# A change to a kernel

A Trainium2 kernel in Tile. Each change is traced through the code before it is run; then its result is given, and at the end why.

## The inputs

From the reference program:

~~~python
D_MODEL = 1024
BATCH = 1
SEQ = 512
DEPTH = 1
SSD_EXPAND = 2
D_INNER = SSD_EXPAND * D_MODEL
SSD_HEAD_DIM = 64
SSD_HEADS = D_INNER // SSD_HEAD_DIM
SSD_GROUPS = 4
SSD_HEADS_PER_GROUP = SSD_HEADS // SSD_GROUPS
D_STATE = 128
D_CONV = 5
SSD_CHUNK = 128
CONV_DIM = D_INNER + 2 * SSD_GROUPS * D_STATE
NORM_EPS = 1e-5
ATTN_HEAD_DIM = 64
DIL_PATTERNS = ((128, 1), (512, 4), (2048, 16))
N_PATTERNS = len(DIL_PATTERNS)
HEADS_PER_PATTERN = 4
ATTN_HEADS = N_PATTERNS * HEADS_PER_PATTERN
ATTN_WIDTH = ATTN_HEADS * ATTN_HEAD_DIM
ATTN_OUT_WIDTH = HEADS_PER_PATTERN * ATTN_HEAD_DIM
D_FF = 4 * D_MODEL
N_BRANCHES = 2
IN_SPLITS = (D_INNER, CONV_DIM, SSD_HEADS, SSD_HEADS, ATTN_WIDTH, ATTN_WIDTH, ATTN_WIDTH, N_BRANCHES * D_MODEL)
IN_COLS = sum(IN_SPLITS)
kernel_name = "hybrid_ssd_dilated_attn_gated_deepnorm"
_drawn_inputs = setup_inputs
def setup_inputs(seed: int = 0) -> dict:
    key = jax.random.key(seed)
    ks = jax.random.split(key, 24)
    beta = (8.0 * DEPTH) ** -0.25
    nrm = lambda k, shape: jax.random.normal(k, shape, dtype=jnp.float32)
    def dt_bias(k):
        dt = jnp.exp(jax.random.uniform(k, (SSD_HEADS,), minval=math.log(1e-3), maxval=math.log(1e-1)))
        return dt + jnp.log(-jnp.expm1(-dt))
    return {
        "x": nrm(ks[0], (BATCH, SEQ, D_MODEL)),
        "w_in": nrm(ks[1], (D_MODEL, IN_COLS)) * D_MODEL ** -0.5,
        "b_gate": 0.02 * nrm(ks[2], (N_BRANCHES * D_MODEL,)),
        "conv_w": nrm(ks[3], (D_CONV, CONV_DIM)) * D_CONV ** -0.5,
        "conv_b": 0.02 * nrm(ks[4], (CONV_DIM,)),
        "dt_bias_f": dt_bias(ks[5]),
        "dt_bias_b": dt_bias(ks[6]),
        "a_log_f": jnp.log(jax.random.uniform(ks[7], (SSD_HEADS,), minval=1.0, maxval=16.0)),
        "a_log_b": jnp.log(jax.random.uniform(ks[8], (SSD_HEADS,), minval=1.0, maxval=16.0)),
        "d_skip": 1.0 + 0.1 * nrm(ks[9], (SSD_HEADS,)),
        "ssd_norm_w": 1.0 + 0.1 * nrm(ks[10], (D_INNER,)),
        "w_proj_ssd": nrm(ks[11], (D_INNER, D_MODEL)) * D_INNER ** -0.5 * beta,
        "w_proj_attn": nrm(ks[12], (ATTN_OUT_WIDTH, D_MODEL)) * ATTN_OUT_WIDTH ** -0.5 * beta,
        "w_out": nrm(ks[13], (D_MODEL, D_MODEL)) * D_MODEL ** -0.5 * beta,
        "ln1_g": 1.0 + 0.1 * nrm(ks[14], (D_MODEL,)),
        "ln1_b": 0.02 * nrm(ks[15], (D_MODEL,)),
        "w_up": nrm(ks[16], (D_MODEL, D_FF)) * D_MODEL ** -0.5 * beta,
        "w_down": nrm(ks[17], (D_FF, D_MODEL)) * D_FF ** -0.5 * beta,
        "ln2_g": 1.0 + 0.1 * nrm(ks[18], (D_MODEL,)),
        "ln2_b": 0.02 * nrm(ks[19], (D_MODEL,)),
    }
def setup_inputs(seed=0):
    import zlib
    import numpy as np
    out = dict(_drawn_inputs(seed))
    spreads = {}
    factors = {'b_gate': 8.0,
     'conv_b': 8.0,
     'd_skip': 6.31,
     'ssd_norm_w': 3.61,
     'ln1_b': 2.86,
     'ln2_b': 2.859}
    for name, (base, spread) in spreads.items():
        noise = np.random.default_rng([zlib.crc32(name.encode()), seed]).standard_normal(out[name].shape)
        drawn = base * np.exp(spread * noise) if base else spread * noise
        out[name] = __import__('jax').numpy.asarray(drawn.astype(out[name].dtype))
    for name, factor in factors.items():
        out[name] = (out[name] * factor).astype(out[name].dtype)
    return out
~~~

## The kernel

This version passes the check below. Parts that the changes do not touch are left out, as marked.

~~~python
import math
from contextlib import ExitStack
import numpy as np
import concourse.bass as bass
import concourse.tile as tile
from concourse import mybir
from concourse._compat import with_exitstack
F32 = mybir.dt.float32
F32R = mybir.dt.float32r
AF = mybir.ActivationFunctionType
ALU = mybir.AluOpType
AX = mybir.AxisListType
P = 128
S = 512
D = 1024
KT = D // P
NCH = S // P
HEADS = 32
GROUPS = 4
HD = 64
EPS = 1e-5
ALPHA = 2.0 ** 0.25
NEG = -1e30
NU = 2
UP_ORDER = [range(8), [4, 5, 6, 7, 0, 1, 2, 3]]
DN_ORDER = [6, 7, 4, 5]
QT = 1.36
CS = 3
WARM = 9
PRIO = 100
TAIL = 4
VC = 416
QT = 1.36
QUOTA = [4, 4, 5, 15]
V_CW, V_CB, V_BG, V_DSK, V_NW = 0, 120, 144, 160, 176
def f32(ap):
    return ap.bitcast(F32)
@with_exitstack
def hybrid_layer_kernel(ctx: ExitStack, tc: tile.TileContext, t: dict, out: bass.AP):
    nc = tc.nc
    act, dve, pool, pe, dma = nc.scalar, nc.vector, nc.gpsimd, nc.tensor, nc.sync
    const = ctx.enter_context(tc.tile_pool(name="const", bufs=1))
    wp = ctx.enter_context(tc.tile_pool(name="wp", bufs=2))
    dram = ctx.enter_context(tc.tile_pool(name="dram", bufs=1, space=bass.MemoryType.DRAM))
    ident = const.tile([P, P], F32, name="ident")
    epsv = const.tile([P, 32], F32, name="epsv")
    pool.memset(epsv[:, 0:1], 4.0 * EPS)
    pool.memset(epsv[:, 1:2], EPS)
    dr_acr = dram.tile([64, S], F32, name="dr_acr")
    dr_ear = dram.tile([64, S], F32, name="dr_ear")
    dr_qk = dram.tile([12, P, S], F32, name="dr_qk")
    dr_v = dram.tile([S, 768], F32, name="dr_v")
    dr_gate = dram.tile([16, P, S], F32, name="dr_gate")
    dr_st = dram.tile([S, 8], F32, name="dr_st")
    dr_w0 = dram.tile([S, 4], F32, name="dr_w0")
    fillers = [("q", j) for j in range(6)] + [("k", j) for j in range(6)] + [("g", j) for j in range(16)]
    def col_tile(kind, j):
        base = {"z": 0, "x": 16, "B": 32, "C": 36, "q": 40, "k": 46, "g": 52}[kind]
        return t["w_in"][base + j]
    class Stream:
        def __init__(self):
            self.srcs, self.raw, self.hl, self.n, self.end = [], {}, {}, 0, None
        def add(self, ap, width=1024, hold=None):
            self.srcs.append((ap, width, hold))
        def load(self, i):
            if i < len(self.srcs) and i not in self.raw and (self.end is None or i < self.end):
                ap, width, hold = self.srcs[i]
                r = wp.tile([P, 1024], F32, name=f"wraw{i}", tag="wraw", bufs=3)
                self.raw[i] = r
                if i > 1:
                    dma.dma_start(r[:, :width], ap)
                else:
                    act.dma_start(r[:, :512], ap[:, :512])
        def load_rest(self, i):
            dma.dma_start(self.raw[i][:, 512:], self.srcs[i][0][:, 512:])
        def prep(self, i):
            if i < len(self.srcs) and i not in self.hl and (self.end is None or i < self.end):
# ... lines 78 to 82 left out
                if hold:
                    h = held[hold[0]].tile([P, 1024], F32R, name=f"wh{i}", tag=f"h{hold[1]}", bufs=1)
                    l = held[hold[0]].tile([P, 1024], F32R, name=f"wl{i}", tag=f"l{hold[1]}", bufs=1)
                else:
                    h = wp.tile([P, 1024], F32R, name=f"wh{i}", tag="wh", bufs=2)
                    l = wp.tile([P, 1024], F32R, name=f"wl{i}", tag="wl", bufs=2)
                with tc.high_priority(PRIO):
                    a = act.copy(h[:, :width], r[:, :width])
                    v = dve.tensor_sub(l[:, :width], r[:, :width], f32(h[:, :width]))
# ... lines 92 to 95 left out
        def halves(self, i):
            h = wp.tile([P, 1024], F32R, name=f"wh{i}", tag="wh", bufs=2)
            l = wp.tile([P, 1024], F32R, name=f"wl{i}", tag="wl", bufs=2)
            self.hl[i] = (h, l)
            return h, l, self.raw[i]
        def get(self, ahead=1):
            i = self.n
            self.n += 1
            self.prep(i)
            for j in range(i, i + 4):
                self.load(j)
            for j in range(i + 1, i + 1 + ahead):
                self.prep(j)
            return self.hl.pop(i)
    held = {}
    ws = Stream()
    pinned = {}
    def pin(key, ins):
        if key in pinned:
            tc.add_manual_dep(ins.ins, pinned[key], mybir.DependencyInfo(mybir.DependencyClass.NoSync, mybir.DependencyReason.DATA), reason="order")
        pinned[key] = ins.ins.name
        return ins
    def on_act(fn, *args, **kw):
        with tc.high_priority(PRIO):
            return pin("a", fn(*args, **kw))
    def on_dve(fn, *args, **kw):
        with tc.high_priority(PRIO):
            return pin("v", fn(*args, **kw))
    def quarters(ps, wh, wl, rs, late="w", first=True, last=True):
# ... lines 125 to 136 left out
    def mm3(ps, ls, rs, first=True, last=True, check=True):
        n = len(ls)
        for i, ((lh, ll), (rh, rl)) in enumerate(zip(ls, rs)):
            pe.matmul(ps, lh, rh, start=(first and i == 0), stop=False, skip_group_check=not check)
            pe.matmul(ps, lh, rl, start=False, stop=False, skip_group_check=not check)
            ins = pe.matmul(ps, ll, rh, start=False, stop=(last and i == n - 1), skip_group_check=not check)
        return ins
    edge = ctx.enter_context(tc.tile_pool(name="edge", bufs=1, side="right"))
    edge.tile([P, 56], F32, name="edge")
    vq_ctx = ExitStack()
    vq = vq_ctx.enter_context(tc.tile_pool(name="vq", bufs=1, side="right"))
    ps_ctx = ExitStack()
    psp = ps_ctx.enter_context(tc.tile_pool(name="psp", bufs=2, space=bass.MemoryType.PSUM))
    def ps_tile(tag, name, bufs):
        return psp.tile([P, 512], F32, name=name, tag=tag, bufs=bufs)
    pa = ExitStack()
    cp = pa.enter_context(tc.tile_pool(name="cp", bufs=1))
    tri = cp.tile([P, 5, P], F32, name="tri")
    vec = cp.tile([P, 192], F32, name="vec")
    dtv = cp.tile([P, P], F32, name="dtv", tag="dtv", bufs=1)
    t_le, t_ge, t_gt, t_lt, ones = (tri[:, i, :] for i in range(5))
    xp = pa.enter_context(tc.tile_pool(name="xp", bufs=1))
    se = pa.enter_context(tc.tile_pool(name="se", bufs=2))
    class Work:
        late = None
        def tile(self, shape, dt, name, tag, bufs):
            home = se if tag in ("sq", "x", "acc", "B", "C") else self.late
            return home.tile(shape, dt, name=name, tag=tag, bufs=bufs)
# ... lines 165 to 168 left out
    for g in range(GROUPS):
# ... lines 170 to 178 left out
        while light or conv:
            if light and (not conv or (na - len(light)) * (nb + 1) <= (nb - len(conv) + 1) * (na - 1)):
                seq.append(light.pop(0))
            else:
                seq.append(conv.pop(0))
        mix.append(seq)
    for k, j in plan0 + mix[0] + mix[1] + mix[2] + mix[3]:
        ws.add(col_tile(k, j))
    xh = [xp.tile([P, S], F32R, name=f"xh{k}") for k in range(KT)]
    xl = [xp.tile([P, S], F32R, name=f"xl{k}") for k in range(KT)]
    xs_hl = list(zip(xh, xl))
    warm = sp.tile([P, S], mybir.dt.bfloat16, name="warm", tag="sq", bufs=2)
    dve.memset(warm, 0.0)
    ps_w = ps_tile("tp", "ps_warm", 3)
    for _ in range(WARM):
        pe.matmul(ps_w, warm[:, :P], warm, start=True, stop=True)
    xr = vq.tile([P, KT, S], F32, name="xr")
# ... lines 196 to 206 left out
    for i, c in ((0, 0), (0, 1), (1, 1), (1, 0)):
        wvq[i, c] = vq.tile([P, 4, VC], F32, name=f"wv{i}{c}")
# ... lines 209 to 214 left out
    tok = cp.tile([P, NCH, P], F32, name="tok")
    acr = cp.tile([P, NCH, 64], F32, name="acr")
    wdec = cp.tile([P, NCH, 64], F32, name="wdec")
    etot = cp.tile([P, NCH, 64], F32, name="etot")
    def first_tiles():
        FH, SH = slice(0, 512), slice(512, 1024)
        bh, bl, br = ws.halves(0)
        ch_, cl, cr = ws.halves(1)
        def x_sub(k):
            on_dve(dve.tensor_sub, xl[k], xr[:, k, :], f32(xh[k]))
        def low(l, r, h, cs):
            on_dve(dve.tensor_sub, l[:, cs], r[:, cs], f32(h[:, cs]))
# ... lines 227 to 239 left out
        for k in range(4, KT):
            on_act(act.copy, xh[k], xr[:, k, :])
            x_sub(k)
            if k == 4:
                low(cl, cr, ch_, SH)
        two = [(kind, ps_tile("mm", f"ps_{kind}0", 3), ws.get(0)) for kind in "BC"]
        steps = [(0, xh, 0), (0, xl, 0)]
        for k in range(1, KT):
            steps += [(0, xh, k), (1, xh, k - 1), (0, xl, k)]
        steps.append((1, xh, KT - 1))
        for n, (wx, xx, k) in enumerate(steps):
            for kind, ps, w in two:
                pe.matmul(ps, w[wx][:, k * P:(k + 1) * P], xx[k], start=(n == 0), stop=(n == len(steps) - 1))
        return two
    def v_dt_stage(two):
        LO, HI = slice(0, 256), slice(256, 512)
# ... lines 256 to 266 left out
        def w_high(p):
            h = vq.tile([P, 4, VC], F32R, name=f"vh{p}", tag="vh", bufs=2)
            l = vq.tile([P, 4, VC], F32R, name=f"vl{p}", tag="vl", bufs=2)
            wops[p] = h, l
            on_act(act.copy, h, w_of[p])
        def w_low(p):
            h, l = wops[p]
            on_dve(dve.tensor_sub, l, w_of[p], f32(h))
        def a_high(p):
            sa = aops[p] = vq.tile([P, 2, 4, 256], F32R, name=f"vs{p}", tag="vs", bufs=3)
            on_act(act.copy, sa[:, 0], a_of[p])
        def a_low(p):
            sa = aops[p]
            on_dve(dve.tensor_sub, sa[:, 1], a_of[p], f32(sa[:, 0]))
        def product(p):
# ... lines 282 to 298 left out
            vo[p] = vq.tile([P, 2, VC], F32, name=f"vo{p}", tag="vo", bufs=3)
        def save(p, q):
            name, row, col, sign = outs[p]
            on_act(act.activation, vo[p][:, q, :], chain[name][q][:, :VC], AF.Copy, scale=sign)
            if q:
                n = min(768, (col + 1) * VC) - col * VC
                dst = dr_v[row * 256:(row + 1) * 256, col * VC:col * VC + n].rearrange("(q p) n -> p q n", p=P)
                if p in (6, 7, 2):
                    pool.dma_start(dst, vo[p][:, :, :n], accum_op=ALU.add)
                else:
                    dma.dma_start(dst, vo[p][:, :, :n])
        def dt_add(p):
            row = outs[p][1]
            part = xb[:, row * 2:row * 2 + 2, :]
            other = part if p in (6, 7) else dtv[:, 0:64].unsqueeze(1).to_broadcast([P, 2, 64])
            on_dve(dve.tensor_add, part, vo[p][:, :, VC - 64:], other)
        def conv_part(kind, ps, ci):
            dst = sp.tile([P, S], F32, name=f"{kind}0", tag=kind, bufs=8 if kind == "x" else 2)
            fm[kind, 0] = dst
            acc = sp.tile([P, S], F32, name=f"acc{ci}", tag="acc", bufs=2)
            w = lambda k: vec[:, V_CW + ci * 5 + k:V_CW + ci * 5 + k + 1]
            def start():
                on_act(act.activation, acc, ps, AF.Identity, bias=vec[:, V_CB + ci:V_CB + ci + 1], scale=w(2))
            def taps(lo, hi):
                for k, (o0, o1, i0, i1) in ((0, (2, S, 0, S - 2)), (1, (1, S, 0, S - 1)), (3, (0, S - 1, 1, S)), (4, (0, S - 2, 2, S)))[lo:hi]:
                    on_dve(dve.scalar_tensor_tensor, acc[:, o0:o1], ps[:, i0:i1], w(k), acc[:, o0:o1], op0=ALU.mult, op1=ALU.add)
            def tanh():
                on_act(act.activation, dst, acc, AF.Tanh)
            def end():
                on_dve(dve.scalar_tensor_tensor, dst, dst, 1.0, acc, op0=ALU.add, op1=ALU.mult)
            return start, taps, tanh, end
        x0 = vq.tile([P, 2, 4, 256], F32R, name="vs0", tag="vs", bufs=3)
# ... lines 331 to 334 left out
        ws.hl[2] = x0h, x0l
        wx = ws.get(0)
        ps_x0 = ps_tile("mm", "ps_x0", 3)
        for _ in quarters(ps_x0, *wx, xs_hl):
            pass
        (b_start, b_taps, b_tanh, b_end), (c_start, c_taps, c_tanh, c_end) = [conv_part(kind, ps, 16 if kind == "B" else 20) for kind, ps, w in two]
        w_high(1)
# ... lines 342 to 423 left out
    def cumsum_stage():
# ... lines 425 to 442 left out
        rows = sp.tile([64, S], F32, name="rows", tag="xw", bufs=1)
        act.copy(rows, pr[:64, :])
        dma.dma_start(dr_acr, rows)
        erows = sp.tile([64, S], F32, name="erows", tag="xwh", bufs=2)
# ... lines 447 to 449 left out
    def conv_silu(ps, ci, dst):
        w = lambda k: vec[:, V_CW + ci * 5 + k:V_CW + ci * 5 + k + 1]
        acc = sp.tile([P, S], F32, name=f"acc{ci}", tag="acc", bufs=2)
        act.activation(acc, ps, AF.Identity, bias=vec[:, V_CB + ci:V_CB + ci + 1], scale=w(2))
        for k, (o0, o1, i0, i1) in ((0, (2, S, 0, S - 2)), (1, (1, S, 0, S - 1)), (3, (0, S - 1, 1, S)), (4, (0, S - 2, 2, S))):
            dve.scalar_tensor_tensor(acc[:, o0:o1], ps[:, i0:i1], w(k), acc[:, o0:o1], op0=ALU.mult, op1=ALU.add)
        act.activation(dst, acc, AF.Tanh)
        dve.scalar_tensor_tensor(dst, dst, 1.0, acc, op0=ALU.add, op1=ALU.mult)
    def tile_task(kind, j):
        wh, wl = ws.get()
        ps = ps_tile("mm", f"ps_{kind}{j}", 3)
        yield from quarters(ps, wh, wl, xs_hl)
        evict(kind, j, ps)
        yield QT
    def evict(kind, j, ps):
        if kind == "x":
            dst = sp.tile([P, S], F32, name=f"x{j}", tag="x", bufs=8)
            conv_silu(ps, j, dst)
            fm["x", j] = dst
        elif kind in "BC":
            dst = sp.tile([P, S], F32, name=f"{kind}{j}", tag=kind, bufs=2)
# ... lines 471 to 476 left out
        elif kind == "g":
            st = xp.tile([P, S], F32, name=f"g{j}", tag="stage", bufs=2)
            act.activation(st, ps, AF.Tanh, scale=0.5, bias=vec[:, V_BG + j:V_BG + j + 1])
            dma.dma_start(dr_gate[j], st)
        else:
            st = xp.tile([P, S], F32, name=f"{kind}{j}", tag="stage", bufs=2)
# ... lines 483 to 489 left out
    def bg(seq):
        for k, j in seq:
            yield from tile_task(k, j)
# ... lines 493 to 497 left out
    def square_split(g):
        sqh = sp.tile([P, S], F32R, name=f"sqh{g}", tag="xw", bufs=1)
        sql = sp.tile([P, S], F32R, name=f"sql{g}", tag="G2", bufs=1)
        act.copy(sqh, tail[g])
        dve.tensor_sub(sql, tail[g], f32(sqh))
        if not onesr:
            onesr.append(cp.tile([P, P], F32R, name="onesr", tag="dtv", bufs=1))
            act.copy(onesr[0], ones)
        sq_hl[g] = sqh, sql
    def norm(g):
        ps = ps_tile("tp", f"ps_ms{g}", 3)
        for i, sq in enumerate(sq_hl.pop(g)):
            pe.matmul(ps, onesr[0], sq, start=(i == 0), stop=(i == 1))
        rr = sp.tile([P, S], F32, name=f"rr{g}", tag="sq", bufs=2)
        act.activation(rr, ps, AF.Ln, bias=epsv[:, 0:1], scale=1.0 / 512.0)
        act.activation(rr, rr, AF.Exp, scale=-0.5)
        for j in range(4 * g, 4 * g + 4):
            dve.scalar_tensor_tensor(ys[j], ys[j], vec[:, V_NW + j:V_NW + j + 1], rr, op0=ALU.mult, op1=ALU.mult)
    def y_out(ys_):
        pys = []
        for n, (g, pr, xt, ms, sqs) in enumerate(ys_):
            py = ps_tile(*(("y", f"ps_y{4 * g + pr}", 2) if n < 2 else ("tp", f"ps_y{4 * g + pr}", 3)))
            for c in range(NCH):
                for hh in range(2):
                    hs = slice((pr * 2 + hh) * HD, (pr * 2 + hh + 1) * HD)
                    pe.matmul(py[hh * HD:(hh + 1) * HD, ch(c)], xt[c][:, hs], ms[hh][:, ch(c)], start=True, stop=True)
            pys.append(py)
        for (g, pr, xt, ms, sqs), py in zip(ys_, pys):
            j = 4 * g + pr
            dve.tensor_add(fm["x", j], fm["x", j], py)
    def gate(ys_):
        for g, pr, xt, ms, sqs in ys_:
            j = 4 * g + pr
            dve.tensor_mul(ys[j], ys[j], fm["x", j])
            sq = sp.tile([P, S], F32, name=f"sq{j}", tag="sq", bufs=2)
            act.activation(sq, ys[j], AF.Square)
            if pr:
                dve.tensor_add(sq, sq, sqs[-1])
            sqs.append(sq)
            tail[g] = sq
    late = [None]
    rows_of, be_of = {}, {}
    def load_rows(h):
        if h < HEADS:
            for d in range(2):
                rows_of[h, d] = sp.tile([P, S], F32, name=f"bc{h}_{d}", tag="bc", bufs=4)
                dma.dma_start(rows_of[h, d], dr_acr[d * 32 + h:d * 32 + h + 1, :].to_broadcast([P, S]))
    def load_be(j):
        if j < 16:
            be_of[j] = sp.tile([P, 2, S], F32, name=f"be{j}", tag="be", bufs=2)
            for hh in range(2):
                dma.dma_start(be_of[j][hh * HD:(hh + 1) * HD], dr_ear.rearrange("(d h) s -> h d s", d=2)[2 * j + hh:2 * j + hh + 1].to_broadcast([HD, 2, S]))
    def ssd(g):
        xs = [fm["x", 4 * g + j] for j in range(4)]
        B, C = fm["B", g], fm["C", g]
# ... lines 553 to 555 left out
        bth = sp.tile([P, S], F32R, name=f"bth{g}", tag="bth", bufs=1)
        btl = sp.tile([P, S], F32R, name=f"btl{g}", tag="btl", bufs=1)
# ... lines 558 to 563 left out
        for i, m in enumerate((t_le, t_ge)):
            cbm = sp.tile([P, NCH, P], F32, name=f"cb{i}_{g}", tag=f"cb{i}", bufs=1)
            dve.tensor_mul(cbm, ps.rearrange("p (c l) -> p c l", c=NCH), m.unsqueeze(1).to_broadcast([P, NCH, P]))
            cb.append(cbm)
        yield 3.0 if g else 10.0
        if late[0]:
# ... lines 570 to 572 left out
        for c0 in range(0, NCH, 2):
# ... lines 574 to 577 left out
            for ps, c in zip(pss, (c0, c0 + 1)):
                xtok = sp.tile([P, S], F32, name=f"xt{g}_{c}", tag="xt", bufs=4)
                act.copy(xtok, ps)
                xt.append(xtok)
            yield 2.0
        bc = lambda ap: ap.unsqueeze(2).to_broadcast([P, 8, HD])
# ... lines 584 to 586 left out
        def weigh(i, d, c):
            hs = slice(d * 32 + g * 8, d * 32 + g * 8 + 8)
            xw = sp.tile([P, S], F32, name=f"xw{g}_{d}_{c}", tag="xw", bufs=1)
            dve.tensor_mul(h3(xw), h3(xt[c]), bc(wdec[:, c, hs]))
            xwh = sp.tile([P, S], F32R, name=f"xwh{g}_{d}_{c}", tag="xwh", bufs=2)
            xwl = sp.tile([P, S], F32R, name=f"xwl{g}_{d}_{c}", tag="xwl", bufs=2)
            ins = act.copy(xwh, xw)
            dve.tensor_sub(xwl, xw, f32(xwh))
            xws.append((xwh, xwl))
            return ins
        weigh(*steps[0])
        ready = late[0]
        for n, (i, d, c) in enumerate(steps):
# ... lines 600 to 606 left out
            pv = sp.tile([P, S], F32, name=f"pv{g}_{d}_{nx}", tag="pv", bufs=6)
            if i == 0:
                act.copy(pv, ps)
            else:
                pool.tensor_mul(h3(pv), h3(prev[d, c]), bc(etot[:, c, hs]))
                with tc.high_priority(PRIO):
                    dve.tensor_add(pv, pv, ps)
            prev[d, nx] = pv
# ... lines 615 to 621 left out
        def head(pr, hh):
            h = g * 8 + pr * 2 + hh
            bf, bb = rows_of.pop((h, 0)), rows_of.pop((h, 1))
            U = sp.tile([P, S], F32, name=f"U{h}", tag="U", bufs=2)
            tag, bufs = (("G1", 4), ("G1", 4), ("xwh", 2), ("xwl", 2))[pr]
            G1 = sp.tile([P, S], F32, name=f"G1_{h}", tag=tag, bufs=bufs)
# ... lines 628 to 638 left out
            else:
                G2 = sp.tile([P, S], F32, name=f"G2_{h}", tag="G2", bufs=1)
# ... lines 641 to 647 left out
        for pr in range(4):
# ... lines 649 to 664 left out
            ms = []
            with tc.issue_after(ins.ins):
                ms.append(head(pr, 0))
            yield 7.0
            if pr == 2 and g == GROUPS - 1:
                y_out(pend)
                gate(pend)
                pend = []
            ms.append(head(pr, 1))
            yield 7.0
            pend.append((g, pr, xt, ms, sqs))
        late[0] = pend
    def run(a, b, ta, tb):
# ... lines 678 to 691 left out
    with tc.manual_schedule(engines={mybir.EngineType.PE}):
# ... lines 693 to 695 left out
        yp = yp_ctx.enter_context(tc.tile_pool(name="yp", bufs=1, side="right", reuse_waits="tile"))
        ys = [yp.tile([P, S], F32, name=f"y{j}", tag="y", bufs=17) for j in range(16)]
        sp.late = pa.enter_context(tc.tile_pool(name="sp", bufs=2, reuse_waits="tile"))
        cums = cumsum_stage()
        for n, _ in enumerate(bg(plan0[3:])):
            if n in (6, 9):
                next(cums, None)
    with tc.manual_schedule(engines={mybir.EngineType.PE}):
        for g in range(GROUPS):
            rest = len(mix[g]) - (TAIL if g == 3 else 0)
# ... lines 706 to 708 left out
        for n, (k, j) in enumerate(mix[3][rest:]):
            for _ in tile_task(k, j):
                pass
            if n == 0:
                square_split(3)
# ... lines 714 to 717 left out
    for n, (d, i) in enumerate(a_order):
# ... lines 719 to 722 left out
        if n >= 12:
            ws.add(t["w_out"][n - 8], hold=("wo", n - 12))
    for k in range(4):
        ws.add(t["w_out"][k])
# ... lines 727 to 729 left out
    mx = mp.enter_context(tc.tile_pool(name="mx", bufs=1, reuse_waits="tile"))
    mixa = [mx.tile([P, S], F32, name=f"mixa{d}", tag="mix", bufs=9) for d in range(8)]
    mixl = []
    ath = [mx.tile([P, S], F32R, name=f"ath{i}") for i in range(2)]
    atl = [mx.tile([P, S], F32R, name=f"atl{i}") for i in range(2)]
    yhp = yp_ctx.enter_context(tc.tile_pool(name="yhp", bufs=1, side="right", reuse_waits="tile"))
    gp = yp_ctx.enter_context(tc.tile_pool(name="gp", bufs=2, side="right", reuse_waits="tile"))
    yh = [yhp.tile([P, S], F32R, name=f"yh{j}") for j in range(16)]
    yl = []
    for j in range(16):
        yl.append(yp.tile([P, S], F32R, name=f"yl{j}", tag="y", bufs=17))
# ... lines 741 to 744 left out
    ap = at_ctx.enter_context(tc.tile_pool(name="ap", bufs=1, reuse_waits="tile"))
    aq = at_ctx.enter_context(tc.tile_pool(name="aq", bufs=1, side="right", reuse_waits="tile"))
    def attention():
        vc = ap.tile([P, 4, 512], F32, name="vc")
        acs = [ap.tile([P, S], F32, name=f"ac{i}", tag="vf", bufs=2) for i in range(2)]
        v0 = ap.tile([P, 5, 256], F32, name="v0")
        qk, pt0 = {}, {}
        def tile_qk(n):
            qk[n] = [(ap if n % 2 else aq).tile([P, S], F32, name=f"{x}{n}", tag=f"{x}{n % 2}", bufs=1) for x in "qk"]
        def load_qk(n):
            dma.dma_start(qk[n][0], dr_qk[n])
            dma.dma_start(qk[n][1], dr_qk[6 + n])
        def tile_pt0(n):
            pt0[n // 4, n % 4] = ap.tile([P, 256], F32, name=f"pt0_{n // 4}{n % 4}")
# ... lines 759 to 763 left out
        b12 = ap.tile([P, 8, P], F32, name="b12")
        ptc = {(gg, jj): ap.tile([P, 4, P], F32, name=f"pt{gg}_{jj}") for gg in range(2) for jj in range(4)}
        tts = [ap.tile([P, 4, P], F32, name=f"tt{n}", tag="tt", bufs=3) for n in range(3)]
        st0 = ap.tile([P, NCH, 2, 4], F32, name="st0")
        stc = ap.tile([P, 2, 2, 4, 4], F32, name="stc")
        nm0 = ap.tile([P, NCH, 4], F32, name="nm0")
        nmc = ap.tile([P, 2, 4, 4], F32, name="nmc")
        s0 = ap.tile([P, 4, 2, 4], F32, name="s0")
        mxx = ap.tile([P, 4, 4], F32, name="mxx")
        wg = ap.tile([P, 3, 4, 4], F32, name="wg")
        td = ap.tile([P, 3, 4, 4], F32, name="td")
        w0 = ap.tile([P, NCH, 4], F32, name="w0")
        b0 = aq.tile([P, 4, 256], F32, name="b0")
# ... lines 777 to 783 left out
        def pair_tiles(n, name):
            tag, bufs = (("tp", 3), ("y", 2))[n]
            return [ps_tile(tag, f"{name}_{hh}", bufs) for hh in range(2)]
# ... lines 787 to 798 left out
                    jj = 2 * i + hh
                    for bb in range(2):
                        b = bp * 2 + bb
                        k0, k1 = kr[b]
                        w, o = k1 - k0, k0 - (P * b - 64)
                        pt = pt0[jj, b]
                        dve.tensor_add(pt[:, :w], pss[hh][:, bb * 256 + o:bb * 256 + o + w], b0[:, jj, o:o + w])
                        dve.reduce_max(st0[:, b, 0, jj:jj + 1], pt[:, :w], axis=AX.X)
                        nm = nm0[:, b, jj:jj + 1]
                        dve.tensor_scalar(nm, st0[:, b, 0, jj:jj + 1], -1.0, None, op0=ALU.mult)
                        act.activation(pt[:, :w], pt[:, :w], AF.Exp, bias=nm, accum_out=st0[:, b, 1, jj:jj + 1])
                yield 3.5
        dma.dma_start(vc, dr_v.rearrange("(i r) d -> i r d", r=4)[:, :, 0:512])
        dma.dma_start(v0[:, 1:4, :], dr_v[64:448, 512:768].rearrange("(c p) d -> p c d", p=P))
        dma.dma_start(v0[0:64, 0, :], dr_v[0:64, 512:768])
        dma.dma_start(v0[0:64, 4, :], dr_v[448:512, 512:768])
        dma.dma_start(dr_st.rearrange("(b p) m -> p b m", p=P), st0.rearrange("p b a j -> p b (a j)"))
        for gg in range(2):
            for i in range(2):
                tl = 2 + gg * 2 + i
                tile_qk(tl)
                load_qk(tl)
                qf, kf = qk[tl]
                pss = pair_tiles(i, f"ps_s{tl}")
                for r in range(4):
                    rs = slice(r * P, (r + 1) * P)
                    for hh in range(2):
                        pr = slice(hh * HD, (hh + 1) * HD)
                        pe.matmul(pss[hh][:, rs], qf[pr, rs], kf[pr, rs], start=True, stop=True)
                for hh in range(2):
                    jj = i * 2 + hh
                    pt = ptc[gg, jj]
                    dve.tensor_add(pt, pss[hh].rearrange("p (r k) -> p r k", r=4), b12[:, gg * 4 + jj:gg * 4 + jj + 1, :].to_broadcast([P, 4, P]))
                    ms = stc[:, gg, 0, :, jj]
                    dve.reduce_max(ms, pt, axis=AX.X)
                    nm = nmc[:, gg, jj, :]
                    dve.tensor_scalar(nm, ms, -1.0, None, op0=ALU.mult)
                    for r in range(4):
                        act.activation(pt[:, r, :], pt[:, r, :], AF.Exp, bias=nm[:, r:r + 1], accum_out=stc[:, gg, 1, r, jj:jj + 1])
                yield 4.0
        dma.dma_start(s0, dr_st.rearrange("(i r) (a j) -> i r a j", r=4, a=2))
        m = [s0[:, :, 0, :], stc[:, 0, 0], stc[:, 1, 0]]
        den = [s0[:, :, 1, :], stc[:, 0, 1], stc[:, 1, 1]]
        dve.tensor_tensor(mxx, m[1], m[2], op=ALU.max)
        dve.tensor_tensor(mxx, mxx, m[0], op=ALU.max)
        for q in range(3):
            dve.tensor_sub(wg[:, q], m[q], mxx)
        act.activation(wg, wg, AF.Exp)
        for q in range(3):
            dve.tensor_mul(td[:, q], wg[:, q], den[q])
        dve.tensor_add(td[:, 0], td[:, 0], td[:, 1])
        dve.tensor_add(td[:, 0], td[:, 0], td[:, 2])
        dve.reciprocal(td[:, 0], td[:, 0])
        for q in range(3):
            dve.tensor_mul(wg[:, q], wg[:, q], td[:, 0])
        dma.dma_start(dr_w0.rearrange("(i r) j -> i r j", r=4), wg[:, 0])
        dma.dma_start(w0, dr_w0.rearrange("(b p) j -> p b j", p=P))
        yield 9.0
        pcl, pn = {}, {}
        nt = [0]
        def tt_tile(name):
            nt[0] += 1
            n = nt[0] % 7
            if n < 4:
                return (aq, ap)[n // 2].tile([P, 4, P], F32, name=name, tag=("q0", "k0", "q1", "k1")[n], bufs=1)
            return ap.tile([P, 4, P], F32, name=name, tag="tt", bufs=3)
        def class_t(i, hh, gg):
            jj = 2 * i + hh
            pt = ptc[gg, jj]
            dve.tensor_mul(pt, pt, wg[:, 1 + gg, :, jj].unsqueeze(2).to_broadcast([P, 4, P]))
            ps = ps_tile("tp", f"ps_pt{gg}_{jj}", 3)
            for r in range(4):
                pe.transpose(ps[:, r * P:(r + 1) * P], pt[:, r, :], ident)
            tt = tt_tile(f"tt{gg}_{jj}")
            act.copy(tt.rearrange("p r q -> p (r q)"), ps)
            return tt
        def class_v(i, ptt):
            pcl[i] = ps_tile("y", f"ps_ac{i}", 2)
            for r in range(4):
                for gg in range(2):
                    for hh in range(2):
                        v = vc[:, r, (gg * 2 + i) * P + hh * HD:(gg * 2 + i) * P + (hh + 1) * HD]
                        pe.matmul(pcl[i][hh * HD:(hh + 1) * HD, r * P:(r + 1) * P], v, ptt[hh, gg][:, r, :], start=(gg == 0), stop=(gg == 1))
        cuts = [[(0, 64, 0), (64, 192, 1)], [(0, 128, 1), (128, 256, 2)], [(0, 128, 2), (128, 256, 3)], [(0, 128, 3), (128, 192, 4)]]
        def near_t(i, b):
            w = kr[b][1] - kr[b][0]
            for hh in range(2):
                pt = pt0[2 * i + hh, b]
                dve.tensor_scalar(pt[:, :w], pt[:, :w], w0[:, b, 2 * i + hh:2 * i + hh + 1], None, op0=ALU.mult)
            ps = ps_tile("tp", f"ps_pn{i}_{b}", 3)
            tt = tt_tile(f"tn{i}_{b}")
            for hh in range(2):
                for q, (c0, c1, ck) in enumerate(cuts[b]):
                    pe.transpose(ps[:c1 - c0, (q * 2 + hh) * P:(q * 2 + hh + 1) * P], pt0[2 * i + hh, b][:, c0:c1], ident)
            if all(c1 - c0 == P for c0, c1, _ in cuts[b]):
                act.copy(tt.rearrange("p r q -> p (r q)"), ps)
            else:
                for q, (c0, c1, ck) in enumerate(cuts[b]):
                    act.copy(tt[:c1 - c0, 2 * q:2 * q + 2, :], ps[:c1 - c0, q * 256:(q + 1) * 256].rearrange("p (h q) -> p h q", h=2))
            return tt
        def near_v(i, b, tt):
            if b == 0:
                pn[i] = ps_tile("y", f"ps_an{i}", 2)
            for q, (c0, c1, ck) in enumerate(cuts[b]):
                for hh in range(2):
                    pr = slice(hh * HD, (hh + 1) * HD)
                    n = c1 - c0
                    pe.matmul(pn[i][pr, b * P:(b + 1) * P], v0[:n, ck, (2 * i + hh) * HD:(2 * i + hh + 1) * HD], tt[:n, q * 2 + hh, :], start=(q == 0), stop=(q == 1))
            if b == NCH - 1:
                merge(i)
        def merge(i):
            ac = acs[i]
            act.copy(ac.rearrange("p (i r) -> p i r", r=4), pcl[i].rearrange("p (r i) -> p i r", r=4))
            dve.tensor_add(ac, ac, pn[i])
            act.copy(ath[i], ac)
            dve.tensor_sub(atl[i], ac, f32(ath[i]))
        todo = []
        def later():
            while todo:
                todo.pop(0)()
        for i in range(2):
            tts = {}
            for hh in range(2):
                for gg in range(2):
                    tts[hh, gg] = class_t(i, hh, gg)
                    yield 1.4
            later()
            todo.append(lambda i=i, tts=tts: class_v(i, tts))
            for b in range(NCH):
                tt = near_t(i, b)
                yield 2.4
                if b == 2:
                    later()
                todo.append(lambda i=i, b=b, tt=tt: near_v(i, b, tt))
        later()
    ps_a = {}
    def proj_a(d, i):
        wh, wl = ws.get()
        if i == 0:
            ps_a[d] = ps_tile("mm", f"ps_pa{d}", 3)
        ps = ps_a[d]
        yield from quarters(ps, wh, wl, y_hl[i * 8:i * 8 + 8], "y" if d == 0 else "w", i == 0, i == 1)
        if i == 1:
            ga = gp.tile([P, S], F32, name=f"ga{d}", tag="ga", bufs=3)
            dma.dma_start(ga, dr_gate[d])
            dve.scalar_tensor_tensor(mixa[d], ga, 1.0, ps, op0=ALU.add, op1=ALU.mult)
        yield QT
    def proj_b(d):
        wh, wl = wb[d // 4]
        o = (d % 4) * 2
        gb = gbs[d]
        ps = ps_tile("tp", f"ps_pb{d}", 3)
        mm3(ps, [(wh[:, (o + k) * P:(o + k + 1) * P], wl[:, (o + k) * P:(o + k + 1) * P]) for k in range(2)], list(zip(ath, atl)))
        dve.scalar_tensor_tensor(gb, gb, 1.0, ps, op0=ALU.add, op1=ALU.mult)
        dve.tensor_add(gb, gb, mixa[d])
        mixl.append(mx.tile([P, S], F32R, name=f"mixl{d}", tag="mix", bufs=9))
        act.copy(mixh[d], gb)
        dve.tensor_sub(mixl[d], gb, f32(mixh[d]))
    def proj_bg(order):
        for d, i in order:
            yield from proj_a(d, i)
    with tc.manual_schedule(engines={mybir.EngineType.PE}):
        run(attention(), proj_bg(a_order[:12]), 73.0, 48 * QT)
    at_ctx.close()
    mh = mp.enter_context(tc.tile_pool(name="mh", bufs=1, reuse_waits="tile"))
    mixh = [mh.tile([P, S], F32R, name=f"mixh{d}") for d in range(8)]
    held["wo"] = mp.enter_context(tc.tile_pool(name="wop", bufs=1, reuse_waits="tile"))
    wb_ctx = ExitStack()
    held["wb"] = wb_ctx.enter_context(tc.tile_pool(name="wbp", bufs=1, reuse_waits="tile"))
    gbp = wb_ctx.enter_context(tc.tile_pool(name="gbp", bufs=1, reuse_waits="tile"))
    gbs = [gbp.tile([P, S], F32, name=f"gb{d}") for d in range(8)]
    for d in range(8):
        dma.dma_start(gbs[d], dr_gate[8 + d])
    wb = [ws.get() for _ in range(2)]
    wo, wu = [], []
    for d, i, bs in ((6, 0, (0, 1)), (6, 1, (2, 3)), (7, 0, (4, 5)), (7, 1, (6, 7))):
        for _ in proj_a(d, i):
            pass
        wo.append(ws.get())
        for q in bs:
            proj_b(q)
    wb_ctx.close()
    yp_ctx.close()
    ps_ctx.close()
    lp = ctx.enter_context(tc.tile_pool(name="lp", bufs=1, side="right", reuse_waits="tile"))
    h1 = [lp.tile([P, D], F32, name=f"h1_{i}") for i in range(4)]
    st2 = [lp.tile([P, 3, 6], F32, name=f"st2_{i}") for i in range(4)]
    ht_ctx = ExitStack()
    hp = ht_ctx.enter_context(tc.tile_pool(name="hp", bufs=1, side="right", reuse_waits="tile"))
    ht = hp.tile([P, 2, KT, S], F32R, name="ht")
    hth, htl = ht[:, 0], ht[:, 1]
    hf_ctx = ExitStack()
    hf = hf_ctx.enter_context(tc.tile_pool(name="hf", bufs=1, side="right", reuse_waits="tile")).tile([P, KT, S], F32, name="hf")
    def load_ln(pool_, i):
        g = pool_.tile([P, 2, D], F32, name=f"ln{i}")
        dma.dma_start(g, t["ln"][2 * i:2 * i + 2].rearrange("(o a) d -> o a d", o=1).to_broadcast([P, 2, D]))
        return g
    ln_end = []
    def layer_norm(r, g, eps, tag):
        with tc.high_priority(PRIO):
            ln_end.append(layer_norm_(r, g, eps, tag))
    def layer_norm_(r, g, eps, tag):
        st = lp.tile([P, 2, 6], F32, name=f"st{tag}", tag="bst", bufs=2)
        mv = lp.tile([P, 32], F32, name=f"mv{tag}", tag="bmv", bufs=2)
        for i in range(2):
            dve.bn_stats(st[:, i, :], r[:, i * 512:(i + 1) * 512])
        dve.bn_aggr(mv[:, 0:2], st)
        act.activation(mv[:, 1:2], mv[:, 1:2], AF.Sqrt, bias=epsv[:, eps:eps + 1])
        dve.reciprocal(mv[:, 1:2], mv[:, 1:2])
        dve.scalar_tensor_tensor(r, r, mv[:, 0:1], g[:, 0, :], op0=ALU.subtract, op1=ALU.mult)
        return dve.scalar_tensor_tensor(r, r, mv[:, 1:2], g[:, 1, :], op0=ALU.mult, op1=ALU.add)
    for b in range(NU, 4):
        ws.add(t["w_up"][b])
    ws.end = len(ws.srcs)
    for c in range(2):
        for i in DN_ORDER:
            ws.add(t["w_dn"][1, c, i], hold=("dn", i) if c else None)
    pw = ctx.enter_context(tc.tile_pool(name="pw", bufs=1, space=bass.MemoryType.PSUM, reuse_waits="tile"))
    def bank(n, name):
        return pw.tile([P, 512], F32, name=name, tag=f"b{n}", bufs=1)
    pso_b = [(6, 7), (5, 2), (3, 4), (0, 1)]
    pso_t = [bank(n, f"ps_o{n}") for n in range(8)]
    pso = [[pso_t[n] for n in b] for b in pso_b]
    def out_mm(i, k, wh, wl):
        ts_ = slice(i * P, (i + 1) * P)
        for c in range(2):
            cs = slice(c * 512, (c + 1) * 512)
            mm3(pso[i][c], [(mixh[k][:, ts_], mixl[k][:, ts_])], [(wh[:, cs], wl[:, cs])], first=(k == 0), last=(k == KT - 1))
    wu_ctx = ExitStack()
    held["wu"] = wu_ctx.enter_context(tc.tile_pool(name="wu", bufs=1, side="right", reuse_waits="tile"))
    for k in range(4):
        w = ws.get(2)
        if 0 < k <= NU:
            wu.append(ws.get(1))
        for i in range(4):
            out_mm(i, k, *w)
        if k == 0:
            g1 = load_ln(held["wu"], 0)
        dma.dma_start(h1[k], t["x"][k * P:(k + 1) * P, :])
    def out_tail(i):
        for k in range(4):
            out_mm(i, 4 + k, *wo[k])
            if i == 3 and k == 1:
                h1_transpose(1)
        for c in range(2):
            cs = slice(c * 512, (c + 1) * 512)
            dve.scalar_tensor_tensor(h1[i][:, cs], h1[i][:, cs], 2.0 * ALPHA, pso[i][c], op0=ALU.mult, op1=ALU.add)
        layer_norm(h1[i], g1, 0, f"a{i}")
    def h1_transpose(i):
        ts_ = slice(i * P, (i + 1) * P)
        for q in range(2):
            ps = bank(pso_b[i][q], f"ps_ht{i}{q}")
            for k in range(4):
                pe.transpose(ps[:, k * P:(k + 1) * P], h1[i][:, (q * 4 + k) * P:(q * 4 + k + 1) * P], ident)
            hs = hth[:, q * 4:q * 4 + 4, ts_]
            p3 = ps.rearrange("p (k s) -> p k s", k=4)
            act.copy(hs, p3)
            dve.tensor_sub(htl[:, q * 4:q * 4 + 4, ts_], p3, f32(hs))
            act.copy(hf[:, q * 4:q * 4 + 4, ts_], p3)
    ht_hl = [(hth[:, k, :], htl[:, k, :]) for k in range(KT)]
    pre = []
    def up_mm(ps, wh, wl, ts_):
        for _ in quarters(ps[:, ts_], wh, wl, [(h[:, ts_], l[:, ts_]) for h, l in ht_hl], "h"):
            pass
    def up_first(i):
        pre.append(bank((6, 7, 5, 2)[i], f"ps_u0_{i}"))
        cs = slice(0, 256)
        return quarters(pre[i][:, cs], *wu[i], [(h[:, cs], l[:, cs]) for h, l in ht_hl], "h")
    out_tail(0)
    out_tail(1)
    out_tail(2)
    h1_transpose(0)
    out_tail(3)
    for _ in up_first(0):
        pass
    h1_transpose(2)
    last_up = up_first(1)
    for _ in range(3):
        next(last_up)
    h1_transpose(3)
    for _ in last_up:
        pass
    mp.close()
    fp = ctx.enter_context(tc.tile_pool(name="fp", bufs=1, reuse_waits="tile"))
    r2 = {}
    def up_block(ch, b):
        if b % 4 == 0:
            r2[ch, b // 4] = fp.tile([P, 4, S], F32, name=f"r{ch}_{b // 4}", tag=f"r{b // 4}", bufs=1 + b // 4)
        if ch == 0 and b < NU:
            ps = pre[b]
            up_mm(ps, *wu[b], slice(256, 512))
        else:
            ps = bank((0, 1)[b % 2], f"ps_u{ch}_{b}")
            up_mm(ps, *ws.get(), slice(0, 512))
        r = r2[ch, b // 4][:, b % 4, :]
        act.activation(r, ps, AF.Relu)
        act.activation(r, r, AF.Square)
    for b in range(NU):
        up_block(0, b)
    wu_ctx.close()
    LO, HI = slice(0, 256), slice(256, 512)
    mov = {"A11": (ht, 0, LO), "A12": (ht, 4, LO), "A22": (ht, 4, HI), "S3": (ht, 0, HI)}
    def act_split(name, src):
        if name == "S3":
            d = ht[:, :, 0:4, HI]
        else:
            d = fp.tile([P, 2, 4, 256], F32R, name=name)
            mov[name] = (d, 0, slice(0, 256))
        act.copy(d[:, 0], src)
        dve.tensor_sub(d[:, 1], src, f32(d[:, 0]))
    def act_sums():
        a11, a12, a21, a22 = hf[:, 0:4, LO], hf[:, 4:8, LO], hf[:, 0:4, HI], hf[:, 4:8, HI]
        s3 = fp.tile([P, 4, S], F32, name="s3", tag="r1", bufs=2)[:, :, LO]
        dve.tensor_sub(s3, a11, a21)
        dve.tensor_sub(a22, a21, a22)
        act_split("S1", a22)
        dve.tensor_sub(a11, a22, a11)
        act_split("S2", a11)
        dve.tensor_add(a12, a12, a11)
        act_split("S4", a12)
        return s3
    PAIRS = [(0, 4), (0, 6)] + [(ch, b) for ch in range(1, 4) for b in (4, 6, 0, 2)]
    raw_w, op_w = {}, {}
    xw_ = {}
    def pair_load(n, j):
        if n < len(PAIRS):
            ch, b = PAIRS[n]
            raw_w[n, j] = wp.tile([P, 1024], F32, name=f"pr{n}_{j}", tag="wraw", bufs=3)
            dma.dma_start(raw_w[n, j], t["w_up"][ch * 8 + b + j])
    slot_n = [2]
    LENT = {"pc0": 1, "pd1": 3}
    def slot(name):
        if name in LENT:
            both = qp.tile([P, 2, 1024], F32R, name=name, tag=f"wq{LENT[name]}", bufs=1)
            return both[:, 0, :], both[:, 1, :]
        if name in ("pb0", "pc1"):
            return [qp.tile([P, 1024], F32R, name=f"{name}{x}", tag=f"c{x}", bufs=2) for x in "hl"]
        s_ = slot_n[0] % 3
        slot_n[0] += 1
        if s_ < 2:
            return [wp.tile([P, 1024], F32R, name=f"{name}{x}", tag=f"w{x}", bufs=2) for x in "hl"]
        return [fp.tile([P, 1024], F32R, name=f"{name}{x}", tag=f"x{x}", bufs=1) for x in "hl"]
    def wsplit(h, l, src):
        act.copy(h, src)
        dve.tensor_sub(l, src, f32(h))
    K0, K1 = slice(0, 512), slice(512, 1024)
    def pair_prep(n, e):
        if n >= len(PAIRS):
            return
        r0, r1 = raw_w[n, 0], raw_w.get((n, 1))
        if e == 0:
            h, l = slot(f"pa{n}")
            wsplit(h, l, r0)
            op_w[n, "B11"], op_w[n, "B21"] = (h, l, K0), (h, l, K1)
        elif e == 1:
            h, l = slot(f"pb{n}")
# ... lines 1155 to 1173 left out
    def qmul(ps, a, n, w, first):
        src, k0, cs = mov[a]
        h, l, ws_ = op_w.pop((n, w))
        seq = [(h, x, k) for k in range(4) for x in range(2)] + [(l, 0, k) for k in range(4)]
        for i, (w_, x, k) in enumerate(seq):
            wk = slice(ws_.start + k * P, ws_.start + (k + 1) * P)
            pe.matmul(ps[:, LO], w_[:, wk], src[:, x, k0 + k, cs], start=(first and i == 0), stop=(i == 11), skip_group_check=not first)
    px = {}
    def half(n, f, cs):
        ch, b = PAIRS[n]
        b += f
        return r2[ch, b // 4][:, b % 4, cs]
    def temp(name):
        return fp.tile([P, 256], F32, name=name, tag=name[:2], bufs=1)
    def relu2(r):
        act.activation(r, r, AF.Relu)
        act.activation(r, r, AF.Square)
    def up_seg(n, seg):
# ... lines 1192 to 1194 left out
        if seg == 0:
            if b % 4 == 0:
                r2[ch, b // 4] = fp.tile([P, 4, S], F32, name=f"r{ch}_{b // 4}", tag=f"r{b // 4}", bufs=1 + b // 4)
# ... lines 1198 to 1232 left out
    SLOTS = [dict(B11=0, B12=1, B22=2, B21=3), dict(B11=2, B12=1, B21=0, B22=3), dict(B11=3, B12=1, B21=2, B22=0)]
    def load_quarter(ch, name):
        if ch < 3:
            half_, c = int(name[1]) - 1, int(name[2]) - 1
            q = qp.tile([P, 2, 1024], F32, name=f"wq{ch}_{name}", tag=f"wq{SLOTS[ch][name]}", bufs=1)
            for j in range(2):
                dma.dma_start(q[:, j, :], t["w_dn"][ch // 2, c, (ch % 2) * 4 + half_ * 2 + j])
            quarter[ch, name] = q
    SEQ = [1, 5, 6, 3, 7, 2, 4]
    def acts(ch):
        return r2[ch, 0][:, :, LO], r2[ch, 1][:, :, LO], r2[ch, 0][:, :, HI], r2[ch, 1][:, :, HI]
    def operands(ch, p):
        a11, a12, a21, a22 = acts(ch)
        b11, b12, b21, b22 = [quarter.get((ch, x)) for x in ("B11", "B12", "B21", "B22")]
        return {1: (a11, b11), 5: (a21, b11), 6: (a21, b11), 3: (a21, b22), 7: (a11, b12), 2: (a12, b21), 4: (a22, b11)}[p]
    def add_halves(dst, src):
        for j in range(2):
            pool.dma_start(dst[:, j, :], src[:, j, :], accum_op=ALU.add)
    def sums(ch, p):
        a11, a12, a21, a22 = acts(ch)
        b11, b12, b21, b22 = [quarter.get((ch, x)) for x in ("B11", "B12", "B21", "B22")]
        if p == 1:
            add_halves(b11, b12)
# ... lines 1256 to 1260 left out
        elif p == 6:
            add_halves(b11, b21)
            dve.scalar_tensor_tensor(a11, a21, -1.0, a22, op0=ALU.mult, op1=ALU.subtract)
            dve.tensor_add(a21, a12, a21)
        load = {3: "B11", 7: "B12", 2: "B22", 4: "B21"}.get(p)
        if load:
            load_quarter(ch + 1, load)
    def split(ch, p):
        a, w = operands(ch, p)
        ah = fp.tile([P, 4, 256], F32R, name=f"ah{ch}{p}", tag="ah", bufs=2)
        al = fp.tile([P, 4, 256], F32R, name=f"al{ch}{p}", tag="al", bufs=2)
# ... lines 1272 to 1274 left out
        for j in range(2):
            h = qp.tile([P, 1024], F32R, name=f"ch{ch}{p}{j}", tag="ch", bufs=2)
            l = qp.tile([P, 1024], F32R, name=f"cl{ch}{p}{j}", tag="cl", bufs=2)
            act.copy(h, w[:, j, :])
            dve.tensor_sub(l, w[:, j, :], f32(h))
            wc.append((h, l))
        return ah, al, wc
    def prepare(ch, n):
        if n == 7:
            ch, n = ch + 1, 0
        if ch == 3:
            return None
        ops = split(ch, SEQ[n])
        sums(ch, SEQ[n])
        return ops
    BANKS = {"X": (0, 1), "Z": (3, 4)}
    chain = {}
    OUTS = {1: ("X", (0, 0, 1)), 5: ("Z", (1, 1, 1)), 6: ("X", (0, 1, -1)), 3: ("Z", (0, 1, 1)), 7: ("X", (1, 1, -1)), 2: ("Z", (0, 0, 1)), 4: ("X", (1, 0, 1))}
# ... lines 1293 to 1323 left out
    pair_load(1, 0)
    with tc.issue_after(ln_end[-1].ins):
        pair_prep(0, 0)
    hf_ctx.close()
    qp = wq_ctx.enter_context(tc.tile_pool(name="qp", bufs=1, side="right", reuse_waits="tile"))
    with tc.issue_after(ln_end[-1].ins):
        pair_prep(0, 1)
    act_split("S3", s3)
    load_quarter(0, "B11")
    with tc.manual_schedule(engines={mybir.EngineType.PE}):
        up_seg(0, 0)
        pair_prep(0, 2)
# ... lines 1336 to 1355 left out
    def down_next(c, n):
        return product(c, SEQ[n], ops)
    with tc.manual_schedule(engines={mybir.EngineType.PE}):
        for c in range(3):
            for q in range(4):
# ... lines 1361 to 1374 left out
                for _ in pr:
                    pass
                if q < 3:
                    ops = prepare(c, 2 * q + 1)
                pair_prep(n + 1, 0)
                up_seg(n, 2)
                if q < 3:
                    for _ in product(c, SEQ[2 * q + 1], ops):
                        pass
                    ops = prepare(c, 2 * q + 2)
                else:
# ... lines 1386 to 1395 left out
    dn = held["dn"] = ctx.enter_context(tc.tile_pool(name="dn", bufs=1, side="right", reuse_waits="tile"))
    g2 = load_ln(dn, 1)
    ff = {}
    def split_pair(n):
        i = DN_ORDER[n] - 4
        src = r2[3, i // 2][:, (i % 2) * 2:(i % 2) * 2 + 2, :]
        if n % 2:
            fh = fp.tile([P, 2, S], F32R, name=f"fh{n}", tag="ah", bufs=2)
            fl = fp.tile([P, 2, S], F32R, name=f"fl{n}", tag="al", bufs=2)
        else:
            hl = fp.tile([P, 4, S], F32R, name=f"fhl{n}", tag="r1", bufs=2)
            fh, fl = hl[:, 0:2, :], hl[:, 2:4, :]
        act.copy(fh, src)
        dve.tensor_sub(fl, src, f32(fh))
        ff[n] = (fh, fl)
    def ln_half(i, c, mv):
        cs = slice(c * 512, (c + 1) * 512)
        dve.scalar_tensor_tensor(h1[i][:, cs], h1[i][:, cs], mv[:, 0:1], g2[:, 0, cs], op0=ALU.subtract, op1=ALU.mult)
        dve.scalar_tensor_tensor(h1[i][:, cs], h1[i][:, cs], mv[:, 1:2], g2[:, 1, cs], op0=ALU.mult, op1=ALU.add)
        dma.dma_start(out[i * P:(i + 1) * P, cs], h1[i][:, cs])
    def down_mm(ps, i, n, w, q, width):
        ts_ = slice(i * P, (i + 1) * P)
        for kk in range(2):
            ws_ = slice(kk * 512 + q * width, kk * 512 + (q + 1) * width)
            mm3(ps[:, :width], [(ff[n][0][:, kk, ts_], ff[n][1][:, kk, ts_])], [(w[0][:, ws_], w[1][:, ws_])], first=(n == 0 and kk == 0), last=(n == 3 and kk == 1))
    def add_out(ps, i, col, width, slot):
        hs = slice(col, col + width)
        dve.tensor_add(h1[i][:, hs], h1[i][:, hs], ps[:, :width])
        dve.bn_stats(st2[i][:, slot, :], h1[i][:, hs])
# ... lines 1425 to 1427 left out
    for n in range(4):
        w = ws.get()
        for i in range(4):
            down_mm(pss[i], i, n, w, 0, 512)
    wt = [ws.get() for _ in range(4)]
    for i in range(4):
        add_out(pss[i], i, 0, 512, 0)
    for i in range(4):
# ... lines 1436 to 1441 left out
        mv = lp.tile([P, 32], F32, name=f"mvb{i}", tag="bmv", bufs=2)
# ... lines 1443 to 1462 left out
    def cols(w):
        k, n = w.shape
        return c(w.reshape(k // P, P, n // P, P).transpose(2, 1, 0, 3)).reshape(n // P, P, k)
# ... lines 1466 to 1485 left out
def kernel(**inputs):
# ... lines 1487 to 1490 left out
    for name, a in _layout({k: np.asarray(v) for k, v in inputs.items()}).items():
        arrays[f"in_{name}_dram"] = a
        aps[name] = nc.dram_tensor(f"in_{name}_dram", a.shape, mybir.dt.from_np(a.dtype), kind="ExternalInput").ap()
    out = nc.dram_tensor("out_0_dram", (S, D), F32, kind="ExternalOutput").ap()
    with tile.TileContext(nc) as tc:
        hybrid_layer_kernel(tc, aps, out)
    r = _run(nc, [arrays], core_ids=[0])
    return np.asarray(r.results[0]["out_0_dram"]).reshape(1, S, D)
~~~

## The check

Each version is built for the chip and then run in the instruction-level simulator with its race detector on. The run must end, and the outputs must be finite and agree with the reference within bounds. A version can fail by a data race, a semaphore race, a deadlock, NaN or inf, wrong values, a read of memory that it has not written, or a refusal by the build. The simulator fills memory that was never written with NaN and refuses most reads of bytes that still belong to an earlier tile. Tile gives a tile its slot at its first write; tiles of one tag take their slots in the order in which the code first writes them, while other ready work may be reordered; a deadlock over slots is found when the kernel is built. The race detector takes semaphore waits and drains, with what follows from them, as order. Queue order serves between TensorE's matmuls and transposes, except in the row-tile case below; on another engine it does not order a compute instruction's write after an earlier compute instruction's read, whatever the distance. It also counts as data races, when nothing orders them, two engines on one PSUM bank and 32-partition quadrant, reads included; two matmuls from different row tiles of one tiling mode into one bank and quadrant; and two Pool instructions in which different Q7 cores both read or both write the same 16 partitions, the cores being counted from each operand's start partition. A wait on an engine's compute instruction covers its earlier compute instructions. Most reads of SBUF or PSUM bytes last written under another tensor's name are refused, padding included.

## Change 1, to the kernel above

~~~diff
--- before.py
+++ after.py
@@ -971,12 +971,13 @@
         dma.dma_start(gbs[d], dr_gate[8 + d])
     wb = [ws.get() for _ in range(2)]
     wo, wu = [], []
-    for d, i, bs in ((6, 0, (0, 1)), (6, 1, (2, 3)), (7, 0, (4, 5)), (7, 1, (6, 7))):
-        for _ in proj_a(d, i):
-            pass
-        wo.append(ws.get())
-        for q in bs:
-            proj_b(q)
+    with tc.manual_schedule(engines={mybir.EngineType.PE}):
+        for d, i, bs in ((6, 0, (0, 1, 2)), (6, 1, (3, 4, 5)), (7, 0, (6, 7)), (7, 1, ())):
+            for _ in proj_a(d, i):
+                pass
+            wo.append(ws.get())
+            for q in bs:
+                proj_b(q)
     wb_ctx.close()
     yp_ctx.close()
     ps_ctx.close()
~~~

### Trace

1. The diff has one hunk with two alterations.
- The four-trip loop goes inside `tc.manual_schedule(engines={mybir.EngineType.PE})`. This touches the TensorE order of `proj_a` (PSUM tag "mm", bufs 3) and `proj_b` (PSUM tag "tp", bufs 3).
- The `bs` lists change from (0,1),(2,3),(4,5),(6,7) to (0,1,2),(3,4,5),(6,7),(). This touches `mixl` (pool `mx`, tag "mix", bufs 9), `mixh`, `gbs`, `mixa`, `wb`. No shape, engine or semaphore line changes.

2. The new order, run by hand. `proj_a` writes `mixa[d]` only under `if i == 1:`, with `dve.scalar_tensor_tensor(mixa[d], ga, 1.0, ps, ...)`.
- Trip (6,0): matmuls into `ps_a[6]`, no `mixa` write; `ws.get()`; `proj_b` 0, 1, 2.
- Trip (6,1): writes `mixa[6]`; `ws.get()`; `proj_b` 3, 4, 5.
- Trip (7,0): matmuls into `ps_a[7]`, no `mixa` write; `ws.get()`; `proj_b` 6, 7.
- Trip (7,1): writes `mixa[7]`; `ws.get()`; no `proj_b`.

3. Who writes each `mixa[q]` before `proj_b(q)` reads it in `dve.tensor_add(gb, gb, mixa[d])`? The definition of `a_order` is left out. The printed `proj_bg(a_order[:12])` takes twelve entries and the loop supplies (6,0),(6,1),(7,0),(7,1), so the twelve are both halves of d = 0 to 5.
- `mixa[0..5]` are written in the earlier `run(...)`, before the loop. `proj_b` 0 to 5 read written tiles.
- `mixa[6]` is written in trip (6,1) and read in trip (7,0). The write comes first.
- `mixa[7]` is read by `proj_b(7)` in trip (7,0). Its only writer is in trip (7,1), later in the program.
In the passing order `proj_b(7)` sat in trip (7,1), after `proj_a(7, 1)`. The change moves the read ahead of the write.

4. Could Tile still put the write first? Dependencies come from the order in which accesses are traced. When `dve.tensor_add(gb, gb, mixa[7])` is traced, `mixa[7]` has no earlier access; it was only declared in `mixa = [mx.tile([P, S], F32, name=f"mixa{d}", tag="mix", bufs=9) ...]`. So there is no read-after-write edge. The later write in trip (7,1) is a write after a read, which keeps the read first. The read covers 128 partitions × 512 fp32 of a tile nothing has written. The bytes of a "mix" slot then are unwritten or belong to an earlier tile, such as a released `mixa`, and such a read is refused. The fault does not depend on timing.

5. Does the tag "mix" run out of slots and stop the build first? Nine slots, given at first write. `mixl[d]` is first written by `dve.tensor_sub(mixl[d], gb, f32(mixh[d]))`, after the `tensor_add` that is the last printed read of `mixa[d]`. All `mixl` stay live until `out_mm`.
- Start: `mixa0..5`, 6 held.
- `proj_b` 0, 1, 2: each frees one `mixa` and takes one `mixl`; 6 held.
- Trip (6,1): `mixa6` taken, 7 held; `proj_b` 3, 4, 5 keep it at 7 (`mixl0..5`, `mixa6`).
- `proj_b(6)`: `mixa6` freed, `mixl6` taken, 7 held.
- `proj_b(7)`: `mixl7` taken, 8 held.
- Trip (7,1): `mixa7` taken, 9 held.
Nine fits `bufs=9` exactly. If `mixa7` were placed at its read instead, the peak is also 9. No slot cycle arises on this tag.

6. Does `mixl[d]` still index the right tile? `mixl.append(...)` runs once per `proj_b`, and the calls come as q = 0, 1, ..., 7 in both versions. At call q the list has q + 1 entries, so `mixl[q]` is the new tile.

7. PSUM tags under the fixed TensorE order. Tag "mm": `ps_a[6]` opens in trip (6,0) and is read in trip (6,1); `ps_a[7]` opens in trip (7,0) and is read in trip (7,1). At most two of three slots are needed. Tag "tp": each `ps_pb{d}` is written by the six matmuls of `mm3` and freed by `dve.scalar_tensor_tensor(gb, gb, 1.0, ps, ...)`, which needs only `gbs[d]` from its DMA and those matmuls. With three per trip, `ps_pb3` needs the slot of `ps_pb0`, whose reader depends on nothing later in the TensorE queue. That chain ends.

8. Accumulation groups. The group in `ps_a[6]` stays open across three `proj_b` groups, each starting with `start=(first and i == 0)`. The Trainium skill, page "PSUM — Partial Sum Buffer", states that such a first matmul clears the written-bits of only the 2 KiB bank holding its output. Each tile is [128, 512] fp32, one whole bank, and `ps_a` and `ps_pb` are live tiles of different tags, so the open sum is in another bank and keeps its bits.

9. The weight stream. The `ws.get()` calls keep their sequence: one in `proj_a`, one for `wo`, per trip. `wb[d // 4]` is fetched before the loop by `wb = [ws.get() for _ in range(2)]`, so `proj_b(4)` and `proj_b(5)`, now one trip earlier, read `wb[1]` after its split. With `o = (d % 4) * 2`, d = 7 gives columns 768 to 1024, inside the 1024 width. The "wh"/"wl" slots (bufs 2) are freed by `proj_a` matmuls that come earlier in TensorE order than the matmuls needing the next slot, so the manual order adds no cycle. The body of `quarters` and the lines that add the `wb` sources are left out.

10. Does the manual order tie into the bad read? The matmuls of `proj_b(7)` precede those of `proj_a(7, 1)` on TensorE. The write of `mixa[7]` waits for the latter matmuls and for the read in `proj_b(7)`. That read waits only on the earlier `gb` update. The edges run one way, so nothing hangs, and the read executes with `mixa[7]` unwritten.

11. Weighing. One fault is certain on every schedule: `dve.tensor_add(gb, gb, mixa[d])` at d = 7 reads `mixa[7]` one trip before its only write. Slot counts, banks and indices close in steps 5 to 9. NaN or wrong values in `mixh[7]` and `mixl[7]` would only follow from that read, so the read itself is met first. Whether the builder objects to a read of a tile with no slot is not shown by the printed lines; either way the cause is a read of unwritten memory. The forecast is a failure at that read.

Verdict before the run: it reads memory that it has not written, or goes out of bounds (chance of passing: 2 in 100).

### Result

The version read memory that it had not written, or went out of bounds.

~~~text
RuntimeError: Attempt to read data for sbuf tensor mixa7_4783 (id: 691) accessed memory that's potentially conflicting with
  - mixa6_4782 (line 731, id: 690)
~~~

## Trying a fix

Steps 3 and 4 found this fault. The tensor in the message, `mixa7_4783`, is the tile that `proj_b(7)` reads in trip (7,0); the conflicting `mixa6_4782` is another tile of the tag "mix". The repair must place `proj_b(7)` after `proj_a(7, 1)`.

~~~diff
--- before.py
+++ after.py
@@ -973,5 +973,5 @@
     wo, wu = [], []
     with tc.manual_schedule(engines={mybir.EngineType.PE}):
-        for d, i, bs in ((6, 0, (0, 1, 2)), (6, 1, (3, 4, 5)), (7, 0, (6, 7)), (7, 1, ())):
+        for d, i, bs in ((6, 0, (0, 1, 2)), (6, 1, (3, 4, 5)), (7, 0, (6,)), (7, 1, (7,))):
             for _ in proj_a(d, i):
                 pass
~~~

Every `proj_b(q)` now follows the write of `mixa[q]`, with 6 and 7 as the tight cases, and `mixl` still fills in order 0 to 7. Tag "mix" holds at most nine tiles, even counting `mixl7` beside `mixa7`. The fixed TensorE order stays. The remaining risk is a slot or pool-space cycle through the left-out lines of `prep` and `quarters`, hidden until now by the bad read; it looks small, since the weight fetches keep their order. Chance of passing: 88 in 100.

The patched version passed the check.

The pass confirms that `proj_b(7)` after `proj_a(7, 1)` closes the fault, and no second fault showed; the patched version was not run on a chip. It cures the fault: the read now has an earlier write to wait for. It gives up only the early place of `proj_b(7)`; the manual order and the earlier `proj_b` 2, 4, 5 and 6 stay. The bad read could not have hidden a slot cycle, as the try said: such a cycle is found at the build, which the failing version had passed. That `mixa[0..5]` are written earlier rests on the left-out `a_order`. No other printed place needs mending.

## Why change 1 failed

Tile draws dependencies from the order in which accesses are traced, so a read waits only for a write traced before it. In the passing kernel `(7, 1, (6, 7))` gave `proj_b(7)` that write, since `proj_a(7, 1)` came first in the trip.

On a chip the values would be wrong (not run): the add would take stale bytes, so `mixh[7]` and `mixl[7]` would be wrong and feed `out_mm`.

The trace in hindsight. The forecast was right, and steps 3 and 4 decided it.

Step 3 inferred the contents of the left-out `a_order`, and steps 8 and 9 rested partly on the left-out `quarters`. The patched version's pass agrees with steps 6 to 9. The slot count of step 5 fits the message: the freed slot of `mixa[6]` was open to `mixa[7]`.

The result settles the doubt of step 11: the build accepted the read and the simulator refused it. Of step 4's two cases, the earlier tile's bytes held.

To carry over. When a change regroups consumer calls across loop trips, list for each moved read the trip and condition (here `if i == 1:`) under which its tile is written. The write must come earlier in program order, because Tile adds no wait for a write traced later.
